# RG-LRU gate projections moved from fp32 matmuls to split hi/lo float32r products, with new operand buffers and a new handshake

A Trainium2 kernel in raw Bass, reviewed for correctness before it was run.

## The reference

~~~python
import jax, jax.numpy as jnp
from jax import lax
import numpy as np
D_MODEL = 1024
BATCH = 1
SEQ = 512
DEPTH = 1
DEC_BATCH = 8
DEC_SEQ = 4
PAST_LEN = 4096
PAGE_SIZE = 128
CHUNK = 128
D_A = D_MODEL
H_A = 4
DH_A = D_A // H_A
D_RNN = D_MODEL
H_B = 8
BLK_B = D_RNN // H_B
CONV_W = 4
LRU_C = 8.0
N_GROUPS = 4
E_PER_GROUP = 8
N_EXPERTS = N_GROUPS * E_PER_GROUP
D_EXPERT = 256
TOP_K_INNER = 2
EPS = 1e-6
D_IN = 2 * D_A + D_RNN + 2 * D_MODEL
SPLITS = (D_A, 2 * D_A, 2 * D_A + D_RNN, 2 * D_A + D_RNN + D_MODEL)
kernel_name = 'hybrid_gmlp_rglru_hmoe_step'
def rms_norm(x, g):
    xf = x.astype(jnp.float32)
    y = xf * lax.rsqrt(jnp.mean(xf * xf, axis=-1, keepdims=True) + EPS)
    return (y * g.astype(jnp.float32)).astype(x.dtype)
def layer_norm(x, g, b):
    xf = x.astype(jnp.float32)
    xc = xf - jnp.mean(xf, axis=-1, keepdims=True)
    var = jnp.mean(xc * xc, axis=-1, keepdims=True)
    return (xc * lax.rsqrt(var + EPS) * g.astype(jnp.float32) + b.astype(jnp.float32)).astype(x.dtype)
def chunk_spatial_gating(u, v, w_s, b_s):
    n, s, _ = v.shape
    n_chunks = -(-s // CHUNK)
    pad = n_chunks * CHUNK - s
    vc = jnp.pad(v, ((0, 0), (0, pad), (0, 0))).reshape(n, n_chunks, CHUNK, H_A, DH_A)
    causal = jnp.tril(jnp.ones((CHUNK, CHUNK), dtype=bool))
    w = jnp.where(causal, w_s, jnp.zeros_like(w_s)).astype(v.dtype)
    z = jnp.einsum('hts,bcshk->bcthk', w, vc) + jnp.transpose(b_s).astype(v.dtype)[None, None, :, :, None]
    z = z.reshape(n, n_chunks * CHUNK, D_A)[:, :s]
    return u * z
def causal_depthwise_conv(x, buf, w, b):
    s = x.shape[1]
    xp = jnp.concatenate([buf.astype(x.dtype), x], axis=1)
    y = b.astype(x.dtype) + xp[:, 0:s] * w[0]
    for k in range(1, CONV_W):
        y = y + xp[:, k:k + s] * w[k]
    return y, xp[:, s:]
def block_diag_linear(x, w, b):
    xb = x.reshape(x.shape[:-1] + (H_B, BLK_B))
    y = jnp.einsum('bshi,hij->bshj', xb, w) + b
    return y.reshape(x.shape)
def rg_lru(x, h0, lam, w_a, b_a, w_x, b_x):
    r = jax.nn.sigmoid(block_diag_linear(x, w_a, b_a)).astype(jnp.float32)
    i = jax.nn.sigmoid(block_diag_linear(x, w_x, b_x))
    log_a = -LRU_C * r * jax.nn.softplus(-lam.astype(jnp.float32))
    a = jnp.exp(log_a)
    mult = jnp.sqrt(-jnp.expm1(2.0 * log_a))
    if h0 is None:
        mult = mult.at[:, 0].set(1.0)
    bt = mult * (i * x).astype(jnp.float32)
    if h0 is not None:
        bt = bt.at[:, 0].add(a[:, 0] * h0.astype(jnp.float32))
    def combine(left, right):
        a1, b1 = left
        a2, b2 = right
        return a1 * a2, a2 * b1 + b2
    _, h = lax.associative_scan(combine, (a, bt), axis=1)
    return h.astype(x.dtype), h[:, -1].astype(x.dtype)
def mixer_sublayer(x, h0, conv_buf, norm_g, w_in, ln_g, ln_b, w_s, b_s, conv_w, conv_b,
                   lam, w_a, b_a, w_x, b_x, w_out):
    s = x.shape[1]
    xn = rms_norm(x, norm_g)
    proj = xn @ w_in
    u, v, xr, g_a, g_b = jnp.split(proj, SPLITS, axis=-1)
    u = jax.nn.gelu(u)
    v = layer_norm(jax.nn.gelu(v), ln_g, ln_b)
    y_a = chunk_spatial_gating(u, v, w_s, b_s)
    if conv_buf is None:
        conv_buf = jnp.zeros((x.shape[0], CONV_W - 1, D_RNN), x.dtype)
    xc, new_buf = causal_depthwise_conv(xr, conv_buf, conv_w, conv_b)
    y_b, h_last = rg_lru(xc, h0, lam, w_a, b_a, w_x, b_x)
    merged = jax.nn.sigmoid(g_a) * y_a + jax.nn.sigmoid(g_b) * y_b
    v_rows = v[:, ((s - 1) // CHUNK) * CHUNK:]
    return x + merged @ w_out, h_last, new_buf, v_rows
def hier_moe(x, w_rg, b_rg, w_re, b_re, w_gate, w_up, w_down):
    shp = x.shape
    xf = x.reshape(-1, D_MODEL)
    pg = jax.nn.softmax((xf @ w_rg + b_rg).astype(jnp.float32), axis=-1)
    pg_top, g_idx = lax.top_k(pg, 1)
    e_logits = (xf @ w_re + b_re).astype(jnp.float32).reshape(-1, N_GROUPS, E_PER_GROUP)
    e_in = jnp.take_along_axis(e_logits, g_idx[:, :, None], axis=1)[:, 0]
    pe = jax.nn.softmax(e_in, axis=-1)
    pe_top, e_idx = lax.top_k(pe, TOP_K_INNER)
    w = pg_top * pe_top / jnp.sum(pe_top, axis=-1, keepdims=True)
    expert = g_idx * E_PER_GROUP + e_idx
    gates = jnp.sum(jax.nn.one_hot(expert, N_EXPERTS, dtype=jnp.float32) * w[..., None], axis=1)
    h = jax.nn.silu(jnp.einsum('td,edf->tef', xf, w_gate)) * jnp.einsum('td,edf->tef', xf, w_up)
    h = h * gates.astype(h.dtype)[..., None]
    y = jnp.einsum('tef,efd->td', h, w_down)
    return y.reshape(shp)
def setup_inputs(seed: int = 0) -> dict:
    key = jax.random.key(seed)
    ks = jax.random.split(key, 32)
    f32 = jnp.float32
    nrm = lambda k, shape, scale: jax.random.normal(k, shape, f32) * scale
    a_c = jax.random.uniform(ks[10], (DEPTH, D_RNN), f32, 0.9, 0.999)
    a0 = a_c ** (1.0 / LRU_C)
    return {
        'x_prompt': nrm(ks[0], (BATCH, SEQ, D_MODEL), 1.0),
        'x_sample': nrm(ks[1], (DEC_BATCH, DEC_SEQ, D_MODEL), 1.0),
        'state_lru_h': nrm(ks[2], (DEPTH, DEC_BATCH, D_RNN), 0.5),
        'state_conv': nrm(ks[3], (DEPTH, DEC_BATCH, CONV_W - 1, D_RNN), 1.0),
        'norm1': 1.0 + nrm(ks[4], (DEPTH, D_MODEL), 0.05),
        'w_in': nrm(ks[5], (DEPTH, D_MODEL, D_IN), D_MODEL ** -0.5),
        'ln_g': 1.0 + nrm(ks[6], (DEPTH, D_A), 0.05),
        'ln_b': nrm(ks[7], (DEPTH, D_A), 0.05),
        'w_s': nrm(ks[8], (DEPTH, H_A, CHUNK, CHUNK), CHUNK ** -0.5),
        'b_s': 1.0 + nrm(ks[9], (DEPTH, H_A, CHUNK), 0.1),
        'conv_w': nrm(ks[11], (DEPTH, CONV_W, D_RNN), CONV_W ** -0.5),
        'conv_b': nrm(ks[12], (DEPTH, D_RNN), 0.02),
        'lru_lambda': jnp.log(a0) - jnp.log1p(-a0),
        'w_rg_a': nrm(ks[13], (DEPTH, H_B, BLK_B, BLK_B), BLK_B ** -0.5),
        'b_rg_a': nrm(ks[14], (DEPTH, H_B, BLK_B), 0.02),
        'w_rg_x': nrm(ks[15], (DEPTH, H_B, BLK_B, BLK_B), BLK_B ** -0.5),
        'b_rg_x': nrm(ks[16], (DEPTH, H_B, BLK_B), 0.02),
        'w_out': nrm(ks[17], (DEPTH, D_MODEL, D_MODEL), D_MODEL ** -0.5),
        'norm2': 1.0 + nrm(ks[18], (DEPTH, D_MODEL), 0.05),
        'w_route_group': nrm(ks[19], (DEPTH, D_MODEL, N_GROUPS), D_MODEL ** -0.5),
        'b_route_group': nrm(ks[20], (DEPTH, N_GROUPS), 0.01),
        'w_route_expert': nrm(ks[21], (DEPTH, D_MODEL, N_EXPERTS), D_MODEL ** -0.5),
        'b_route_expert': nrm(ks[22], (DEPTH, N_EXPERTS), 0.01),
        'w_gate': nrm(ks[23], (DEPTH, N_EXPERTS, D_MODEL, D_EXPERT), D_MODEL ** -0.5),
        'w_up': nrm(ks[24], (DEPTH, N_EXPERTS, D_MODEL, D_EXPERT), D_MODEL ** -0.5),
        'w_down': nrm(ks[25], (DEPTH, N_EXPERTS, D_EXPERT, D_MODEL), D_EXPERT ** -0.5),
        'norm_f': 1.0 + nrm(ks[26], (D_MODEL,), 0.05),
    }
def reference(x_prompt, x_sample, state_lru_h, state_conv, norm1, w_in, ln_g, ln_b, w_s, b_s,
              conv_w, conv_b, lru_lambda, w_rg_a, b_rg_a, w_rg_x, b_rg_x, w_out, norm2,
              w_route_group, b_route_group, w_route_expert, b_route_expert,
              w_gate, w_up, w_down, norm_f):
    yp, ys = x_prompt, x_sample
    hp, cp, vp, hs, cs, vs = [], [], [], [], [], []
    for l in range(DEPTH):
        mix_w = (norm1[l], w_in[l], ln_g[l], ln_b[l], w_s[l], b_s[l], conv_w[l], conv_b[l],
                 lru_lambda[l], w_rg_a[l], b_rg_a[l], w_rg_x[l], b_rg_x[l], w_out[l])
        moe_w = (w_route_group[l], b_route_group[l], w_route_expert[l], b_route_expert[l],
                 w_gate[l], w_up[l], w_down[l])
        yp, h, c, v = mixer_sublayer(yp, None, None, *mix_w)
        hp.append(h)
        cp.append(c)
        vp.append(v)
        ys, h, c, v = mixer_sublayer(ys, state_lru_h[l], state_conv[l], *mix_w)
        hs.append(h)
        cs.append(c)
        vs.append(v)
        yp = yp + hier_moe(rms_norm(yp, norm2[l]), *moe_w)
        ys = ys + hier_moe(rms_norm(ys, norm2[l]), *moe_w)
    yp = rms_norm(yp, norm_f)
    ys = rms_norm(ys, norm_f)
    return (yp, ys, jnp.stack(hp), jnp.stack(cp), jnp.stack(vp), jnp.stack(hs), jnp.stack(cs), jnp.stack(vs))
_drawn_inputs = setup_inputs
def setup_inputs(seed=0):
    import zlib
    import numpy as np
    out = dict(_drawn_inputs(seed))
    spreads = {}
    factors = {'b_rg_a': 5.34, 'b_rg_x': 5.368, 'b_route_group': 8.0, 'b_route_expert': 3.867}
    for name, (base, spread) in spreads.items():
        noise = np.random.default_rng([zlib.crc32(name.encode()), seed]).standard_normal(out[name].shape)
        drawn = base * np.exp(spread * noise) if base else spread * noise
        out[name] = __import__('jax').numpy.asarray(drawn.astype(out[name].dtype))
    for name, factor in factors.items():
        out[name] = (out[name] * factor).astype(out[name].dtype)
    return out
~~~

## The kernel before

This version passed the check below.

Parts that the change does not touch are left out, as marked.

~~~python
from contextlib import ExitStack
import concourse.bass as bass
from concourse import mybir
P = 128
D = 1024
KT = D // P
SEQ = 512
NT = SEQ // P
DB, DS = 8, 4
S = DB * DS
TA = SEQ + S
TILES = NT + 1
HEADS = 4
TAPS = 4
NG, EG = 4, 8
NE = NG * EG
NL = NG + NE
FE = 256
CAP = 64
PAIRS = NE // 2
MAXCHUNK = -(-TA // CAP)
EXTRA = 2 * TA // CAP
HEAD = 12
TAIL = PAIRS - HEAD
XC_ = EXTRA + TAIL
EPS = 1e-6
UNITS_V, UNITS_J, UNITS_O = 8, 32, 8
O_FIRST = UNITS_V + UNITS_J
STEPS = O_FIRST + 2 * UNITS_O
POS = (0, 1, 3, 4, 2)
ORDER_A = ((0, 0), (0, 1), (0, 2), (1, 0), (0, 3), (1, 1), (1, 2), (1, 3))
EARLY = range(O_FIRST + 2, O_FIRST + 5)
TILE_AT = (0, 1, 4, 2, 3)
GROUP_A, GROUP_B = (0, 3), (3, 5)
RAW = 4
OUTC = 36
LENGTHS = (0, 1, 2, 3, NT)
READ = (0, 1, NT, 2, 3)
(C_G1, C_W0, C_CB, C_LAM, C_BA, C_BX, C_H0, C_ST, C_G2, C_LG, C_LB) = (0, 1, 5, 6, 7, 8, 9, 17, 41, 42, 43)
NCH = 44
NOWHERE = 4096.0
ODD = 1024.0
MASKED = 1e30
FIRST = 1
# ... lines 45 to 49 left out
ALU = mybir.AluOpType
ACT = mybir.ActivationFunctionType
AX = mybir.AxisListType.X
GELU_K = 0.7978845608028654
GELU_C = 0.044715
class Steps:
# ... lines 56 to 61 left out
    def mark(self, ins):
        self.n += 1
        ins.then_inc(self.sem, 1)
        return self.base + self.n
    def upto(self, count):
        self.eng.wait_ge(self.sem, count)
    def enter(self, i, per, first=0):
        self.start, self.per = self.base + self.n - first * per, per
        self.base, self.n = self.start + i * per, 0
    def leave(self, times):
        assert self.n == self.per, (self.n, self.per)
        self.base, self.n = self.start + times * self.per, 0
def build(nc, x, wmix, wgate, chan, wst, bs, rows, wr, br, wmoe, y, vp, vs, st):
    xnd = nc.dram_tensor("xnd", (TA, D), F32, kind="Internal").ap()
    ytok = nc.dram_tensor("ytok", (2 * TA, D), F32, kind="Internal").ap()
    def at(name, offset, shape, dt=F32):
        return nc.alloc_sbuf_tensor_at(name, shape, dt, offset=BASE + offset)
    K = 1024
    BASE = -(-nc.sbuf_base // 64) * 64
    GU = KT * 512
    EW = GU + 2 * D
# ... lines 83 to 87 left out
    R_V = 161 * K
# ... lines 89 to 91 left out
    XRW = 3 + SEQ + DB * 7
    (XC, A, TR, TI, M, U, U1, GA) = [at(n, R_V + i * tw, [P, TA]) for i, n in
                                     enumerate(("xc", "a", "tr", "ti", "m", "u", "u1", "ga"))]
    XR = at("xr", R_V + 8 * tw, [P, XRW])
    R_M = 97 * K
# ... lines 97 to 105 left out
    R_W = 129 * K
# ... lines 107 to 111 left out
    R_T = 80 * K
# ... lines 113 to 122 left out
    R_E = R_W + 16 * K
# ... lines 124 to 128 left out
    hT = at("hT", R_E + 14 * K, [P, 2, P])
    top = [181 * K]
    def small(name, shape, dt=F32):
        size = 4
        for n in shape[1:]:
            size *= n
        t = at(name, top[0], shape, dt)
        top[0] += -(-size // 32) * 32
        return t
    ch = small("ch", [P, KT, NCH])
# ... lines 139 to 141 left out
    fold = small("fold", [P, S])
    late = top[0]
    wsT = small("wsT", [P, HEADS, P])
    bdiag = small("bdiag", [S, HEADS, S])
    bsh = small("bsh", [P, HEADS, P])
    gw = small("gw", [P, 2, P])
    xs = small("xs", [P, KT, S])
    sq = small("sq", [P, 4, S])
# ... lines 150 to 155 left out
    t8 = small("t8", [P, 5, KT])
    top[0] = max(top[0], late + 8 * K)
    xn2T = at("xn2T", late, [P, KT, 2 * P])
    poshx = at("poshx", late, [P, 2 * TILES, P], BF16)
    key17 = at("key17", late, [1, EXTRA, NE])
    colhx = at("colhx", late + 2560, [P, 2 * TILES, EXTRA], BF16)
    toksx = at("toksx", late + 2912, [P, 2, 2 * TILES, 2, EXTRA], BF16)
    c8 = at("c8", late + 4288, [P, NE, MAXCHUNK - 1])
    c10 = at("c10", late + 5312, [P, 2 * TILES, MAXCHUNK - 1])
    pickx = at("pickx", late + 5632, [P, 2 * TILES, NE])
    rskx = at("rskx", late + 6912, [P, 3, 2 * TILES, EXTRA], BF16)
    tok_at = at("tok_at", late, [P, TA])
    wlast = at("wlast", late + 2176, [P, TA])
    wtmp = at("wtmp", late + 4352, [P, TA])
    slot_at = at("slot_at", late + 6528, [P, 2])
    ms = small("ms", [P, KT, S])
    sp = small("sp", [P, 512])
    xsT = small("xsT", [P, KT, S])
    so = small("so", [P, KT, OUTC])
    wrt = small("wrt", [P, KT, NL])
    brt = small("brt", [P, NL])
    ss = small("ss", [P, TILES])
    rstd = small("rstd", [P, TILES])
    ssa = small("ssa", [P, TILES])
    lg = small("lg", [P, TILES, NL])
    r4 = small("r4", [P, TILES, NG])
    oh = small("oh", [P, TILES, NG])
    r1 = small("r1", [P, 8, TILES])
    key = small("key", [P, TILES, NE])
    ohe = small("ohe", [P, 2, TILES, NE])
    mcnt = small("mcnt", [P, TILES, NE], BF16)
    cum = small("cum", [P, TILES + 1, NE], BF16)
    onesb = small("onesb", [P, P], BF16)
    upperb = small("upperb", [P, P], BF16)
    tokc = small("tokc", [P, 2, 2, 2, TILES], BF16)
    first = small("first", [P, NE])
    iota = small("iota", [P, P])
    slots = small("slots", [P, P])
    tokv = small("tokv", [P, 2, 2, TILES])
    gate = small("gate", [P, 2, TILES])
    T2 = 2 * TILES
    rk = small("rk", [P, 2, TILES])
    (rkx, chk, bx, posx) = [small(n, [P, T2]) for n in ("rkx", "chk", "bx", "posx")]
    caps = small("caps", [P, MAXCHUNK - 1])
    xcnt = small("xcnt", [P, 3, NE])
    cnt17 = small("cnt17", [1, EXTRA])
    rsp = small("rsp", [P, 3, TILES], BF16)
    rsr = small("rsr", [P, TILES])
    rt = small("rt", [P, PAIRS])
# ... lines 205 to 214 left out
    WH, WL = (wh[:, 0, :], wh[:, 1, :], wh2[:]), (wl[:, 0, :], wl[:, 1, :], wl2[:])
    assert BASE + top[0] <= nc.sbuf_usable_end, top[0] / K
    with ExitStack() as ctx:
        ps = ctx.enter_context(nc.psum_tensor("ps", [P, 8, 512], F32))
        def sem(name):
            return ctx.enter_context(nc.semaphore(name))
# ... lines 221 to 225 left out
        last_in = [sem("last_in0"), sem("last_in1")]
        gw_in = sem("gw_in")
        xres_in = [sem("xres_in_a"), sem("xres_in_b")]
        bd_in = sem("bd_in")
# ... lines 230 to 256 left out
        v_gelu = sem("v_gelu")
        v_ready = sem("v_ready")
        z_mm = sem("z_mm")
        z_ready = sem("z_ready")
        sproj = sem("sproj")
        sproj_sb = sem("sproj_sb")
        sproj_T = sem("sproj_T")
        sq_sb = sem("sq_sb")
        xr_ev = sem("xr_ev")
        u_ev = sem("u_ev")
        ga_ev = sem("ga_ev")
        gb_ev = sem("gb_ev")
        u_sq = sem("u_sq")
        u_poly = sem("u_poly")
        u_tanh = sem("u_tanh")
        u_free = sem("u_free")
        conv_done = sem("conv_done")
        gates_mm = sem("gates_mm")
        gates_ev = sem("gates_ev")
        a_ready = sem("a_ready")
        m_poly = sem("m_poly")
        m_sqrt = sem("m_sqrt")
        ya_done = sem("ya_done")
        merged = sem("merged")
        x1_ready = sem("x1_ready")
        n2_ms = sem("n2_ms")
        n2_sq = sem("n2_sq")
        n2_rt = sem("n2_rt")
        xn2_ready = sem("xn2_ready")
        xn2T_mm = sem("xn2T_mm")
        xT2_sb = [sem("xT2_act"), sem("xT2_dve")]
        rows_mm = sem("rows_mm")
        last_tile = sem("last_tile")
        xT2_mm = sem("xT2_mm")
        lg_mm = sem("lg_mm")
        ex_in = sem("ex_in")
        ex_out = sem("ex_out")
# ... lines 294 to 334 left out
        NCONST = 16 * 8
        def v_banks(half):
            return ([0, 1, 2, 3], 4, 6) if half == 0 else ([5, 7, 0, 1], 2, 3)
        O_BANKS = ((0, 1), (2, 5))
        O_ROWS = (6, 7)
# ... lines 340 to 342 left out
        TB = (5, 7, 4, 6, 5, 7, 4, 6)
        PARTS = ((0, GU // 2), (GU // 2, GU), (GU, EW))
        LAST_PARTS = (*PARTS[:2], (GU, GU + D), (GU + D, EW))
        ZB = (4, 5, 2, 3)
        LAST_BANK = (0, 2, 6, 0)
        LGB, TABB, TOTB, WARMB = (3, 3, 3, 3, 1), 0, 5, 2
        RKB = {GROUP_A: 7, GROUP_B: 2}
# ... lines 350 to 356 left out
        def _(sp_):
# ... lines 358 to 391 left out
            def next_units(j):
                for p in range(4):
                    e.wait_ge(lo_ready, j * 4 + (8 + p + 1))
                    e.sem_inc(held, 1)
                    e.wait_ge(sproj, j + 1)
                    e.sem_inc(held, 1)
                    e.dma_start(raw[:, p, :, :], wmix[bass.ds(j * 4 + (12 + p), 1)].rearrange("a p k c -> (a p) k c")).then_inc(raw_in[p], 16)
            next_units(0)
# ... lines 400 to 410 left out
            def residual_in(p):
                t = TILE_AT[p]
                e.dma_start(x1[0:rowsof(t), t, :], xp_tiles[t]).then_inc(xres_in[p >= GROUP_B[0]], 16)
            def row_out(p, count):
                t = TILE_AT[p]
                e.wait_ge(x1_ready, count)
                e.dma_start(xnd[t * P:t * P + rowsof(t), :], x1[0:rowsof(t), t, :]).then_inc(xn_stored, 16)
            step_in(44)
# ... lines 419 to 443 left out
            expert(2, 1, 5)
            def refill(q, count, number):
                for part, used in enumerate((gu_half, gu_mm, pair_mm)):
                    lo, hi = PARTS[part]
                    e.wait_ge(used, count)
                    e.sem_inc(held, 1)
                    for s in range(2):
                        e.dma_start(wslot[q][s][:, lo:hi], wmoe[bass.ds(number + s, 1), :, lo:hi].rearrange(
# ... lines 452 to 456 left out
            nx = e.value_load(nxi[0:1, 0:1], min_val=0, max_val=EXTRA)
            def further(count, m):
                ex = e.value_load(nxi[0:1, bass.ds(m + 1, 1)], min_val=0, max_val=NE - 1)
                for part, used in enumerate((gu_half, gu_mm, pair_mm)):
                    lo, hi = PARTS[part]
                    e.wait_ge(used, count)
                    e.sem_inc(held, 1)
                    e.dma_start(wslot[0][0][:, lo:hi], wmoe[bass.ds(ex, 1), :, lo:hi].rearrange(
                        "a p c -> (a p) c")).then_inc(part_in[part][0][0], 16)
# ... lines 466 to 473 left out
            for part, used in enumerate((gu_half, gu_mm, pair_mm, None)):
                lo, hi = LAST_PARTS[part]
                if used is not None:
                    e.wait_ge(used, nx + (HEAD + 1))
                    e.sem_inc(held, 1)
                for s in range(2):
                    e.dma_start(wslot[1][s][:, lo:hi], wmoe[NE - 2 + s][:, lo:hi]).then_inc(
                        part_in[part][1][s] if part < 3 else last_in[s], 16)
            e.wait_ge(pair_mm, nx + (PAIRS - 2))
            e.sem_inc(held, 1)
            e.dma_start(nf[:], rows[2:3, :].broadcast_to([P, D])).then_inc(const_in, 16)
            e.wait_ge(y_out, nx * 16 + 16 * PAIRS)
            e.sem_inc(held, 1)
            for t in READ:
                r = rowsof(t)
# ... lines 489 to 496 left out
        def _(g):
# ... lines 498 to 522 left out
            g.memset(cum[:, 0, :].rearrange("p (e a) -> p e a", a=2)[:, :, 1:2], ODD / P).then_inc(masks, 1)
            g.dma_start(gw[:], wgate[0]).then_inc(gw_in, 16)
            g.wait_ge(vo_ready, 4)
            g.dma_start(vp, vo[:, 0, :]).then_inc(v_stored, 16)
            g.dma_start(vs, vo[0:S, 1, :]).then_inc(v_stored, 16)
            with g.Fori(1, KT) as j:
                g.wait_ge(gates_mm, FIRST + j)
                g.dma_start(gw[:], wgate[bass.ds(j, 1)].rearrange("a p w c -> (a p) w c")).then_inc(gw_in, 16)
            g.wait_ge(unit_done, STEPS)
            def gather_at(offsets):
                g.indirect_dma_start(
                    out=xg[:, :], out_offset=None, in_=xnd,
                    in_offset=bass.IndirectOffsetOnAxis(ap=offsets, axis=0),
                    bounds_check=TA - 1, oob_is_err=False).then_inc(xg_in, 16)
            def gather(table, column, count):
                g.tensor_copy(colg[:], table[:, 0, column]).then_inc(colg_copied, 1)
                g.wait_ge(colg_copied, count)
                g.sem_inc(held, 1)
                gather_at(colg[:, 0:1])
            def scatter_at(offsets):
                g.indirect_dma_start(
                    out=ytok, out_offset=bass.IndirectOffsetOnAxis(ap=offsets, axis=0),
                    in_=yo[:, :], in_offset=None, bounds_check=2 * TA - 1, oob_is_err=False).then_inc(y_out, 16)
            def scatter(table, column, count):
                g.wait_ge(yo_sb, FIRST + count)
                g.sem_inc(held, 1)
                g.tensor_copy(coly[:], table[:, 1, column]).then_inc(coly_copied, 1)
                g.wait_ge(coly_copied, count)
                g.sem_inc(held, 1)
                scatter_at(coly[:, 0:1])
            g.wait_ge(xn_stored, 16 * TILES)
# ... lines 554 to 560 left out
            with g.Fori(0, HEAD - 2) as G:
                g.wait_ge(xgT_mm, FIRST + G + 2)
                g.sem_inc(held, 1)
                gather(idx, bass.ds(G + 2, 1), G + 2)
                scatter(idx, bass.ds(G, 1), G + 1)
# ... lines 566 to 571 left out
            with g.Fori(0, nx + (TAIL - 2)) as m:
                g.wait_ge(xgT_mm, FIRST + m + (HEAD + 2))
                g.sem_inc(held, 1)
                gather(idxx, bass.ds(m + 2, 1), m + (HEAD + 2))
                scatter(idxx, bass.ds(m, 1), m + (HEAD + 1))
# ... lines 577 to 580 left out
        def _(a):
            own = Steps(a, act_s)
            for first_one in (sproj_sb, xr_ev, u_ev, ga_ev, gates_ev, yo_sb, hT_sb):
                a.sem_inc(first_one, FIRST)
            def split_hi(n, slot, hslot, count):
                a.wait_ge(raw_in[slot], count)
                if n is not None and n >= 2:
                    a.wait_ge(unit_done, n - 1)
                a.activation(WH[hslot], raw[:, slot, :, :].rearrange("p k c -> p (k c)"),
# ... lines 590 to 631 left out
            with a.Fori(0, KT) as j:
# ... lines 633 to 639 left out
                split_hi(None, 2, 0, raw_count(0))
                a.wait_ge(conv_done, FIRST + j)
                a.activation(XR[:, 3:3 + SEQ], ps[:, 0, :], ACT.Copy).then_inc(xr_ev, 1)
                a.wait_ge(sproj_T, FIRST + j + 1)
# ... lines 644 to 660 left out
                a.activation(U1[:], U1[:], ACT.Tanh, scale=GELU_K).then_inc(u_tanh, 1)
                a.wait_ge(gates_mm, FIRST + j + 1)
                for w, T in ((0, TR), (1, TI)):
                    b = hb[:, bass.ds(j, 1), w]
# ... lines 665 to 677 left out
                a.activation(M[:], M[:], ACT.Sqrt).then_inc(m_sqrt, 1)
            def squares(h, p, count):
                t = TILE_AT[p]
                r = rowsof(t)
                a.wait_ge(x1_ready, count)
                a.wait_ge(n2_sq, count - 1)
                a.activation(junk2[0:r, 0:512], x1[0:r, t, h * 512:h * 512 + 512], ACT.Square,
                             accum_out=(ssa, ss)[h][0:r, p:p + 1]).then_inc(n2_sq, 1)
            def xT2_copy(count, k):
                a.wait_ge(xT2_mm, count)
                a.activation(xn2T[:, k:k + 2, :], ps[:, 6, :].rearrange("p (k c) -> p k c", k=2), ACT.Copy).then_inc(xT2_sb[0], 1)
            for m in range(2 * UNITS_O):
# ... lines 690 to 763 left out
        def _(d):
            own = Steps(d, dve_s)
            for first_one in (conv_done, ya_done, merged, xgT_sb, hm_ready):
                d.sem_inc(first_one, FIRST)
            def split_lo(hslot, slot, count):
                d.wait_ge(hi_ready, count)
                d.tensor_tensor(WL[hslot], raw[:, slot, :, :].rearrange("p k c -> p (k c)"),
                                WH[hslot].bitcast(F32), ALU.subtract).then_inc(lo_ready, 1)
            d.memset(ss[:], float(D)).then_inc(ss_ready, 1)
            def x_lo(t):
                for b in range(2):
                    d.wait_ge(xh_ready, 2 * t + b + 1)
                    part = slice(4 * b, 4 * b + 4), slice(t * P, t * P + P)
                    d.tensor_tensor(xl[:, part[0], part[1]], ps[:, TB[2 * t + b], :].rearrange("p (k c) -> p k c", k=4),
                                    xh[:, part[0], part[1]].bitcast(F32), ALU.subtract).then_inc(xl_ready, 1)
            d.wait_ge(g1_in, 16)
            for t in range(TILES):
# ... lines 781 to 822 left out
            def router_constants():
# ... lines 824 to 846 left out
                own.then(d.tensor_copy(hi_, tv))
                own.then(d.tensor_tensor(tokc[:, 1].rearrange("p y s t -> p (y s t)"), tv, hi_, ALU.subtract))
                own.then(d.tensor_tensor(wrt[:], wrt[:], ch[:, :, C_G2:C_G2 + 1].broadcast_to([P, KT, NL]), ALU.mult))
                d.memset(eps[:], EPS)
# ... lines 851 to 861 left out
                r = rowsof(t)
                d.wait_ge(v_gelu, TILES + t + 1)
                own.then(d.bn_stats(bnst[0:r, t, 1, :], v[0:r, t, 512:1024]))
                i = d.bn_aggr(bnag[0:r, t, :], bnst[0:r, t, :, :])
            own.then(i)
            d.tensor_scalar(ss[:], bnag[:, :, 1], EPS, None, ALU.add).then_inc(ms_ready, 1)
            d.wait_ge(sq_ready, 2 * TILES + 1)
            own.then(d.reciprocal(rstd[:], rstd[:]))
            for t in range(TILES):
                r = rowsof(t)
                d.tensor_scalar(v[0:r, t, :], v[0:r, t, :], bnag[0:r, t, 0:1], rstd[0:r, t:t + 1],
                                ALU.subtract, ALU.mult).then_inc(v_ready, 1)
            split_lo(0, 2, UNITS_V + 3)
            own.then(d.memset(XR[:, 0:3], 0.0))
            xrs = XR[:, 3 + SEQ:XRW].rearrange("p (b s) -> p b s", b=DB)
            smp = lambda t: t[:, SEQ:TA].rearrange("p (b s) -> p b s", b=DB)
            def early_lo(n):
                split_lo(split_at(n), n % RAW, n + 1)
            def convolution(j):
                col = lambda c, n=1: ch[:, bass.ds(j, 1), c:c + n].rearrange("p a c -> p (a c)")
                d.wait_ge(gates_mm, FIRST + j)
                own.then(d.tensor_copy(xrs[:, :, 0:3], col(C_ST, 24).rearrange("p (b s) -> p b s", b=DB)))
                d.wait_ge(xr_ev, FIRST + j * 2 + 2)
                own.then(d.tensor_scalar(XC[:, 0:SEQ], XR[:, 3:3 + SEQ], col(C_W0 + 3), col(C_CB), ALU.mult, ALU.add))
                own.then(d.tensor_scalar(smp(XC), xrs[:, :, 3:7], col(C_W0 + 3), col(C_CB), ALU.mult, ALU.add))
                for t in range(3):
                    own.then(d.scalar_tensor_tensor(out=XC[:, 0:SEQ], in0=XR[:, t:t + SEQ], scalar=col(C_W0 + t),
                                                    in1=XC[:, 0:SEQ], op0=ALU.mult, op1=ALU.add))
                    i = d.scalar_tensor_tensor(out=smp(XC), in0=xrs[:, :, t:t + 4], scalar=col(C_W0 + t),
                                               in1=smp(XC), op0=ALU.mult, op1=ALU.add)
                    if t < 2:
                        own.then(i)
                own.then(i)
                sj = so[:, bass.ds(j, 1), :].rearrange("p a c -> p (a c)")
                d.tensor_copy(sj[:, 9:12], XR[:, SEQ:SEQ + 3])
                d.tensor_copy(sj[:, 12:36].rearrange("p (b s) -> p b s", b=DB), xrs[:, :, 4:7]).then_inc(conv_done, 1)
            def channel(j, last):
                col = lambda c, n=1: ch[:, bass.ds(j, 1), c:c + n].rearrange("p a c -> p (a c)")
                sj = so[:, bass.ds(j, 1), :].rearrange("p a c -> p (a c)")
                n0 = UNITS_V
                d.wait_ge(u_sq, j + 1)
                own.then(d.tensor_scalar(U1[:], U1[:], GELU_C, 1.0, ALU.mult, ALU.add))
                d.tensor_tensor(U1[:], U1[:], U[:], ALU.mult).then_inc(u_poly, 1)
                split_lo(0, 0, j * 4 + (n0 + 5))
                d.wait_ge(u_tanh, j + 1)
                own.then(d.scalar_tensor_tensor(out=U1[:], in0=U1[:], scalar=1.0, in1=U[:], op0=ALU.add, op1=ALU.mult))
                d.tensor_tensor(U1[:], U1[:], zT[:, bass.ds(j, 1), :].rearrange("p a t -> p (a t)"), ALU.mult).then_inc(u_free, 1)
                d.wait_ge(u_free, j + 1)
                d.wait_ge(ga_ev, FIRST + j * 2 + 2)
                d.scalar_tensor_tensor(out=GA[:], in0=GA[:], scalar=1.0, in1=U1[:], op0=ALU.add, op1=ALU.mult).then_inc(ya_done, 1)
                d.wait_ge(a_ready, j * 3 + 3)
                d.scalar_tensor_tensor(out=M[:], in0=M[:], scalar=1.0, in1=TR[:], op0=ALU.add, op1=ALU.mult).then_inc(m_poly, 1)
                own.then(d.scalar_tensor_tensor(out=TI[:], in0=TI[:], scalar=1.0, in1=XC[:], op0=ALU.add, op1=ALU.mult))
                split_lo(1, 1, j * 4 + (n0 + 6))
                d.wait_ge(m_sqrt, j + 1)
                own.then(d.memset(M[:, 0:1], 1.0))
                own.then(d.scalar_tensor_tensor(out=TI[:], in0=TI[:], scalar=0.5, in1=M[:], op0=ALU.mult, op1=ALU.mult))
                own.then(d.tensor_tensor(TR[:, 0:DB], smp(A)[:, :, 0], col(C_H0, DB), ALU.mult))
                own.then(d.tensor_tensor(smp(TI)[:, :, 0], smp(TI)[:, :, 0], TR[:, 0:DB], ALU.add))
                own.then(d.memset(smp(A)[:, :, 0], 0.0))
                if last:
                    early_lo(EARLY[0])
                own.then(d.tensor_tensor_scan(XC[:], A[:], TI[:], 0.0, ALU.mult, ALU.add))
                own.then(d.tensor_copy(sj[:, 0:1], XC[:, SEQ - 1:SEQ]))
                own.then(d.tensor_copy(sj[:, 1:9], smp(XC)[:, :, DS - 1]))
                if last:
                    early_lo(EARLY[1])
                d.wait_ge(gb_ev, j * 2 + 2)
                own.then(d.scalar_tensor_tensor(out=M[:, 0:SEQ], in0=ps[:, 3, :], scalar=1.0, in1=XC[:, 0:SEQ],
                                                op0=ALU.add, op1=ALU.mult))
                own.then(d.scalar_tensor_tensor(out=M[:, SEQ:TA], in0=gbs[:], scalar=1.0, in1=XC[:, SEQ:TA],
                                                op0=ALU.add, op1=ALU.mult))
                own.then(d.tensor_tensor(M[:], M[:], GA[:], ALU.add))
                d.wait_ge(v_stored, 32)
                own.then(d.tensor_copy(mh[:, bass.ds(j, 1), :].rearrange("p a t -> p (a t)"), M[:, 0:SEQ]))
                own.then(d.tensor_copy(ms[:, bass.ds(j, 1), :].rearrange("p a t -> p (a t)"), M[:, SEQ:TA]))
                d.tensor_tensor(ml[:, bass.ds(j, 1), :].rearrange("p a t -> p (a t)"), M[:, 0:SEQ],
                                mh[:, bass.ds(j, 1), :].rearrange("p a t -> p (a t)").bitcast(F32),
                                ALU.subtract).then_inc(merged, 1)
                if last:
                    early_lo(EARLY[2])
                else:
                    split_lo(0, 2, j * 4 + (n0 + 7))
            convolution(0)
            d.wait_ge(bt_ready, KT)
            for j in range(KT):
                d.wait_ge(z_mm, j + 1)
                d.scalar_tensor_tensor(
                    out=zT[:, j, 0:SEQ].rearrange("p (c t) -> p c t", c=NT),
                    in0=ps[:, ZB[j % 4], :].rearrange("p (c t) -> p c t", c=NT), scalar=hln[:, j, 0:1],
                    in1=bterm[:, j:j + 1, :].broadcast_to([P, NT, P]), op0=ALU.mult, op1=ALU.add).then_inc(z_ready, 1)
            for j in range(KT):
                d.wait_ge(z_mm, KT + 1)
                d.scalar_tensor_tensor(
                    out=zT[:, j, SEQ:TA].rearrange("p (b s) -> p b s", b=DB),
                    in0=ps[:, ZB[0], j * S:(j + 1) * S].rearrange("p (b s) -> p b s", b=DB), scalar=hln[:, j, 0:1],
                    in1=bterm[:, j:j + 1, 0:DS].broadcast_to([P, DB, DS]), op0=ALU.mult, op1=ALU.add).then_inc(z_ready, 1)
            split_lo(1, 3, UNITS_V + 4)
            d.wait_ge(v_ready, 1 + TILES)
            d.tensor_tensor(vo[:, 0, :], v[:, NT - 1, :], lng[:], ALU.mult).then_inc(vo_ready, 1)
            d.tensor_tensor(vo[0:S, 1, :], v[0:S, NT, :], lng[0:S, :], ALU.mult).then_inc(vo_ready, 1)
            d.wait_ge(vo_ready, 2)
            d.tensor_tensor(vo[:, 0, :], vo[:, 0, :], lnb[:], ALU.add).then_inc(vo_ready, 1)
            d.tensor_tensor(vo[0:S, 1, :], vo[0:S, 1, :], lnb[0:S, :], ALU.add).then_inc(vo_ready, 1)
            channel(0, False)
            with d.Fori(1, KT - 1) as j:
                own.enter(j, 25, 1)
                convolution(j)
                split_lo(1, 3, j * 4 + (UNITS_V + 4))
                channel(j, False)
                own.leave(KT - 1)
            convolution(KT - 1)
            split_lo(1, 3, (KT - 1) * 4 + UNITS_V + 4)
            channel(KT - 1, True)
            def add_rows(half, p, bank):
                t = TILE_AT[p]
                c = slice(half * 512, half * 512 + 512)
                r = rowsof(t)
                d.scalar_tensor_tensor(out=x1[0:r, t, c], in0=ps[0:r, bank, :], scalar=0.5, in1=x1[0:r, t, c],
                                       op0=ALU.mult, op1=ALU.add).then_inc(x1_ready, 1)
            def xT2_copy(count, bank, k):
                d.wait_ge(xT2_mm, count)
                d.tensor_copy(xn2T[:, k:k + 2, :], ps[:, bank, :].rearrange("p (k c) -> p k c", k=2)).then_inc(xT2_sb[1], 1)
            def bc2(t, n):
                return t.rearrange("p s (t a) -> p s t a", a=1).broadcast_to([P, t.shape[1], t.shape[2], n])
# ... lines 987 to 994 left out
            def route_groups(a, b):
# ... lines 996 to 1000 left out
                first_max(oh[:, a:b, :], lg[:, a:b, 0:NG], a, b, r1[:, 0, a:b], NG, ALU.not_equal)
                d.tensor_tensor(r4[:, a:b, :], lg[:, a:b, 0:NG], bc(r1[:, 0, a:b], NG), ALU.subtract).then_inc(ex_in, 1)
                own.then(d.scalar_tensor_tensor(
                    out=lg[:, a:b, NG:NL].rearrange("p t (g e) -> p t g e", e=EG),
# ... lines 1005 to 1012 left out
            def route_count(a, b):
# ... lines 1014 to 1024 left out
                own.upto(own.base + own.n)
                d.sem_inc(cnt_in, 1)
            def route_columns(a, b):
                pairs = ohe[:, :, a:b, :].rearrange("p s t (e h) -> p s t e h", h=2)
# ... lines 1029 to 1033 left out
            def rstd_parts(a, b):
                own.then(d.tensor_copy(rsp[:, 0, a:b], rstd[:, a:b]))
                own.then(d.tensor_tensor(rsr[:, a:b], rstd[:, a:b], rsp[:, 0, a:b], ALU.subtract))
                own.then(d.tensor_copy(rsp[:, 1, a:b], rsr[:, a:b]))
                own.then(d.tensor_tensor(rsp[:, 2, a:b], rsr[:, a:b], rsp[:, 1, a:b], ALU.subtract))
            def rstd_columns(a, b):
                for part in range(3):
# ... lines 1041 to 1053 left out
            for m in range(2 * UNITS_O):
# ... lines 1055 to 1072 left out
                if m == 12:
# ... lines 1074 to 1076 left out
                    add_rows(0, 4, O_BANKS[0][1])
                if m < 2 * UNITS_O - 2 and n + 2 not in EARLY:
                    split_lo(split_at(n + 2), (n + 2) % RAW, n + 3)
                if m == 7:
# ... lines 1081 to 1127 left out
            route_slots(*GROUP_B, 1)
            d.tensor_tensor(r1[:, 2, :], r1[:, 5, :], r1[:, 4, :], ALU.subtract).then_inc(ex_in, 1)
            d.wait_ge(tab_mm, 1)
            d.tensor_scalar(idx[:].rearrange("p y c -> p (y c)"), ps[:, TABB, 0:2 * PAIRS], -1.0, NOWHERE,
# ... lines 1132 to 1146 left out
            def extra_tables():
# ... lines 1148 to 1150 left out
                own.then(d.tensor_tensor_scan(xcnt[:, 1, :], ones[:, 0:NE], xcnt[:, 0, :], 0.0, ALU.mult, ALU.add))
                own.then(d.tensor_tensor(xcnt[:, 2, :], xcnt[:, 1, :], xcnt[:, 0, :], ALU.subtract))
                own.then(d.tensor_copy(nxi[0:1, 0:1], xcnt[0:1, 1, NE - 1:NE]))
                own.then(d.tensor_tensor(key17[0:1], xcnt[0:1, 1:2, :].broadcast_to([1, EXTRA, NE]),
# ... lines 1155 to 1261 left out
        def _(pe):
            for first_one in (sproj_T, gates_mm, xgT_mm):
                pe.sem_inc(first_one, FIRST)
            def keep_warm(n, bank, of):
                for _ in range(n):
                    pe.matmul(ps[:, bank, :], of[:], row(of[:], 4), start=True, stop=True)
            def product(out, sh, sl, mh_, ml_, start, stop):
                pe.matmul(out, sh, mh_, start=start, stop=False)
                pe.matmul(out, sl, mh_, start=False, stop=False)
# ... lines 1271 to 1278 left out
            def v_rows(half, before, after_unit):
                banks, sbank, fbank = v_banks(half)
                for u in range(4):
# ... lines 1282 to 1286 left out
                    for t in range(NT):
                        before(u, t)
                        for kk in range(2):
                            k = 2 * u + kk
                            c = slice(kk * 512, kk * 512 + 512)
                            tok = slice(t * P, t * P + P)
                            last = product(ps[:, banks[t], :], xh[:, k, tok], xl[:, k, tok], wh[:, n % 2, c], wl[:, n % 2, c],
                                           k == 0, k == KT - 1)
                    before(u, NT)
                    last.then_inc(unit_done, 1)
                    after_unit(u)
            def fold_rows(bank, count):
                pe.wait_ge(vsum, count)
                pe.matmul(ps[0:S, bank, :], fold[:], sp[:], start=True, stop=True).then_inc(vfold, 1)
            def nothing(*_):
# ... lines 1302 to 1362 left out
            def channel_tile(j, z_here):
# ... lines 1364 to 1371 left out
                for p, freed in enumerate((xr_ev, u_ev, ga_ev, None)):
                    pe.wait_ge(hi_ready, j * 4 + (UNITS_V + p + 1))
                    pe.wait_ge(lo_ready, j * 4 + (UNITS_V + p + 1))
                    if z_here and p < 2:
                        pe.wait_ge(v_gelu, 2 * TILES - 2 + p)
                    if freed is not None:
                        pe.wait_ge(freed, FIRST + j * 2)
                    else:
                        pe.wait_ge(merged, FIRST + j)
                    for k in range(KT):
                        c = slice(k * P, k * P + P)
                        i = product(ps[:, p, :], wh[:, p % 2, c], wl[:, p % 2, c], xh[:, k, :], xl[:, k, :], k == 0, k == KT - 1)
                    i.then_inc(unit_done, 1)
                    if p == 1 and z_here:
                        z_mixing()
                    if p == 0:
                        pe.wait_ge(sproj_sb, FIRST + j + 1)
                        pe.wait_ge(gates_ev, FIRST + j * 4)
                        for u in range(4):
                            i = pe.matmul(ps[:, 7, u * S:(u + 1) * S], sp[:, u * P:(u + 1) * P], fold[:], start=True, stop=True)
                        i.then_inc(sproj_T, 1)
                    if p == 2:
                        pe.wait_ge(conv_done, FIRST + j + 1)
                        pe.wait_ge(gw_in, j * 16 + 16)
                        pe.wait_ge(sq_sb, j + 1)
                        pe.wait_ge(z_ready, 2 * KT)
                        pe.wait_ge(gates_ev, FIRST + j * 4)
                        for w in range(2):
                            pe.matmul(ps[:, 4 + w, :], gw[:, w, :], XC[:, 0:SEQ], start=True, stop=True)
                            i = pe.matmul(ps[:, 7, (4 + w) * S:(5 + w) * S], gw[:, w, :], XC[:, SEQ:TA], start=True, stop=True)
                        i.then_inc(gates_mm, 1)
            channel_tile(0, True)
            with pe.Fori(1, KT) as j:
                channel_tile(j, False)
            def o_unit(n, group, half, u, before):
                pe.wait_ge(hi_ready, n + 1)
                pe.wait_ge(lo_ready, n + 1)
                before(half, u)
                if group == 0 and u % 2:
                    other = O_FIRST + ORDER_A.index((half, u - 1))
                    sample_rows((other % RAW, n % RAW), u, O_ROWS[half], ms)
                for i, t in enumerate(((0, 1), (2, 3))[group]):
                    tok = slice(t * P, t * P + P)
                    for kk in range(2):
                        k = 2 * u + kk
                        c = slice(kk * 512, kk * 512 + 512)
                        last = product(ps[:, O_BANKS[half][i], :], mh[:, k, tok], ml[:, k, tok], WH[split_at(n)][:, c], WL[split_at(n)][:, c],
                                       k == 0, k == KT - 1)
                    if n == STEPS - 1 and i == 0:
                        last.then_inc(last_tile, 1)
                last.then_inc(unit_done, 1)
            def a_before(half, u):
                pe.wait_ge(merged, FIRST + 2 * u + 2)
# ... lines 1425 to 1557 left out
            def pair(G, q, weights_in, next_rows):
# ... lines 1559 to 1585 left out
                for f in range(2):
                    if f == 1 and not next_rows:
                        for s in halves:
                            pe.wait_ge(last_in[s], 16)
# ... lines 1590 to 1642 left out
_INS = ["x", "wmix", "wgate", "chan", "wst", "bs", "rows", "wr", "br", "wmoe"]
_OUTS = [("y", (TA, D)), ("vp", (P, D)), ("vs", (S, D)), ("st", (P, KT, OUTC))]
# ... lines 1645 to 1670 left out
def kernel(**inputs):
# ... lines 1672 to 1677 left out
    for name in _INS:
        a = _np.ascontiguousarray(laid[name])
        arrays[f"in_{name}"] = a
        args.append(nc.dram_tensor(f"in_{name}", a.shape, mybir.dt.from_np(a.dtype), kind="ExternalInput").ap())
    for name, shape in _OUTS:
        args.append(nc.dram_tensor(f"out_{name}", shape, F32, kind="ExternalOutput").ap())
# ... lines 1684 to 1691 left out
~~~

## The change

The prompt part of the two block-diagonal gate products is computed as a three-term hi/lo product in float32r, as other large products already are, instead of by plain fp32 matmuls. The Vector engine splits the gate weights into `gwh`/`gwl` one channel tile ahead and splits the convolution output into `xch`/`xcl`. To save SBUF, the four buffers are laid over memory that belongs to other phases: the router's scratch, and the region at `late`. A new semaphore `xc_ready` lets TensorE start the gates as soon as the parts are ready, without waiting for the state copies behind `conv_done`.

~~~diff
--- before.py
+++ after.py
@@ -177,13 +177,19 @@
     ss = small("ss", [P, TILES])
     rstd = small("rstd", [P, TILES])
     ssa = small("ssa", [P, TILES])
     lg = small("lg", [P, TILES, NL])
+    router = top[0]
     r4 = small("r4", [P, TILES, NG])
     oh = small("oh", [P, TILES, NG])
     r1 = small("r1", [P, 8, TILES])
     key = small("key", [P, TILES, NE])
     ohe = small("ohe", [P, 2, TILES, NE])
+    gwh = at("gwh", router, [P, 2, P], F32R)
+    gwl = at("gwl", router + K, [P, 2, P], F32R)
+    assert top[0] >= router + 2 * K
+    xch = at("xch", late, [P, SEQ], F32R)
+    xcl = at("xcl", late + 2 * K, [P, SEQ], F32R)
     mcnt = small("mcnt", [P, TILES, NE], BF16)
     cum = small("cum", [P, TILES + 1, NE], BF16)
     onesb = small("onesb", [P, P], BF16)
     upperb = small("upperb", [P, P], BF16)
@@ -271,8 +277,9 @@
         u_tanh = sem("u_tanh")
         u_free = sem("u_free")
         conv_done = sem("conv_done")
         gates_mm = sem("gates_mm")
+        xc_ready = sem("xc_ready")
         gates_ev = sem("gates_ev")
         a_ready = sem("a_ready")
         m_poly = sem("m_poly")
         m_sqrt = sem("m_sqrt")
@@ -876,8 +883,13 @@
             xrs = XR[:, 3 + SEQ:XRW].rearrange("p (b s) -> p b s", b=DB)
             smp = lambda t: t[:, SEQ:TA].rearrange("p (b s) -> p b s", b=DB)
             def early_lo(n):
                 split_lo(split_at(n), n % RAW, n + 1)
+            def gate_parts(j, count):
+                d.wait_ge(gates_mm, FIRST + j)
+                d.wait_ge(gw_in, count)
+                own.then(d.tensor_copy(gwh[:], gw[:]))
+                own.then(d.tensor_tensor(gwl[:], gw[:], gwh[:].bitcast(F32), ALU.subtract))
             def convolution(j):
                 col = lambda c, n=1: ch[:, bass.ds(j, 1), c:c + n].rearrange("p a c -> p (a c)")
                 d.wait_ge(gates_mm, FIRST + j)
                 own.then(d.tensor_copy(xrs[:, :, 0:3], col(C_ST, 24).rearrange("p (b s) -> p b s", b=DB)))
@@ -891,8 +903,11 @@
                                                in1=smp(XC), op0=ALU.mult, op1=ALU.add)
                     if t < 2:
                         own.then(i)
                 own.then(i)
+                own.then(d.tensor_copy(xch[:], XC[:, 0:SEQ]))
+                own.then(d.tensor_tensor(xcl[:], XC[:, 0:SEQ], xch[:].bitcast(F32), ALU.subtract))
+                d.sem_inc(xc_ready, 1)
                 sj = so[:, bass.ds(j, 1), :].rearrange("p a c -> p (a c)")
                 d.tensor_copy(sj[:, 9:12], XR[:, SEQ:SEQ + 3])
                 d.tensor_copy(sj[:, 12:36].rearrange("p (b s) -> p b s", b=DB), xrs[:, :, 4:7]).then_inc(conv_done, 1)
             def channel(j, last):
@@ -912,8 +927,10 @@
                 d.wait_ge(a_ready, j * 3 + 3)
                 d.scalar_tensor_tensor(out=M[:], in0=M[:], scalar=1.0, in1=TR[:], op0=ALU.add, op1=ALU.mult).then_inc(m_poly, 1)
                 own.then(d.scalar_tensor_tensor(out=TI[:], in0=TI[:], scalar=1.0, in1=XC[:], op0=ALU.add, op1=ALU.mult))
                 split_lo(1, 1, j * 4 + (n0 + 6))
+                if not last:
+                    gate_parts(j + 1, j * 16 + 32)
                 d.wait_ge(m_sqrt, j + 1)
                 own.then(d.memset(M[:, 0:1], 1.0))
                 own.then(d.scalar_tensor_tensor(out=TI[:], in0=TI[:], scalar=0.5, in1=M[:], op0=ALU.mult, op1=ALU.mult))
                 own.then(d.tensor_tensor(TR[:, 0:DB], smp(A)[:, :, 0], col(C_H0, DB), ALU.mult))
@@ -941,8 +958,9 @@
                 if last:
                     early_lo(EARLY[2])
                 else:
                     split_lo(0, 2, j * 4 + (n0 + 7))
+            gate_parts(0, 16)
             convolution(0)
             d.wait_ge(bt_ready, KT)
             for j in range(KT):
                 d.wait_ge(z_mm, j + 1)
@@ -964,9 +982,9 @@
             d.tensor_tensor(vo[:, 0, :], vo[:, 0, :], lnb[:], ALU.add).then_inc(vo_ready, 1)
             d.tensor_tensor(vo[0:S, 1, :], vo[0:S, 1, :], lnb[0:S, :], ALU.add).then_inc(vo_ready, 1)
             channel(0, False)
             with d.Fori(1, KT - 1) as j:
-                own.enter(j, 25, 1)
+                own.enter(j, 29, 1)
                 convolution(j)
                 split_lo(1, 3, j * 4 + (UNITS_V + 4))
                 channel(j, False)
                 own.leave(KT - 1)
@@ -1390,15 +1408,15 @@
                         for u in range(4):
                             i = pe.matmul(ps[:, 7, u * S:(u + 1) * S], sp[:, u * P:(u + 1) * P], fold[:], start=True, stop=True)
                         i.then_inc(sproj_T, 1)
                     if p == 2:
-                        pe.wait_ge(conv_done, FIRST + j + 1)
+                        pe.wait_ge(xc_ready, j + 1)
                         pe.wait_ge(gw_in, j * 16 + 16)
                         pe.wait_ge(sq_sb, j + 1)
                         pe.wait_ge(z_ready, 2 * KT)
                         pe.wait_ge(gates_ev, FIRST + j * 4)
                         for w in range(2):
-                            pe.matmul(ps[:, 4 + w, :], gw[:, w, :], XC[:, 0:SEQ], start=True, stop=True)
+                            product(ps[:, 4 + w, :], gwh[:, w, :], gwl[:, w, :], xch[:], xcl[:], True, True)
                             i = pe.matmul(ps[:, 7, (4 + w) * S:(5 + w) * S], gw[:, w, :], XC[:, SEQ:TA], start=True, stop=True)
                         i.then_inc(gates_mm, 1)
             channel_tile(0, True)
             with pe.Fori(1, KT) as j:
~~~

## The check

The check is the build for the chip, then a run in the instruction-level simulator with its race detector on. The run must end, and the outputs must be finite and agree with the reference within bounds. The ways it can end:

A. it passes
B. a data race: two accesses to the same memory (SBUF, PSUM or DRAM) that nothing orders, a PSUM bank conflict among them
C. a semaphore race: a wait that different increments can meet, or an increment or clear that is not ordered with a wait and can change what the wait sees
D. deadlock or hang: instructions wait on each other for ever, whether the build finds the cycle, the simulator stops, or the run times out
E. NaN or inf turns up in an output or on the way
F. wrong values: finite, but they differ from the reference by more than the check allows
G. a read of memory that was never written or still holds another tile's data, or an access out of bounds
H. the build refuses the kernel: no space, an operand or instruction that the hardware rules do not allow, or a check of the builder such as low-precision accumulation
I. the chip stops the program with an error

## The review, before the run

**Placement of `xch`/`xcl` (highest risk).** `late = top[0]` is taken just before `wsT`, `bdiag`, `bsh` and `gw` are allocated.
- `wsT` is 4·128·4 = 2048 bytes per partition, at late+0 to 2048. `xch` (`at("xch", late, [P, SEQ], F32R)`) covers exactly those bytes.
- `bdiag` takes 512 bytes (2048 to 2560) and `bsh` takes 2048 (2560 to 4608). `xcl`, at late+2048 to 4096, covers all of `bdiag` and the first 1536 bytes of `bsh`.
- `gw` starts at late+4608 and is not touched.

The existing tenants of `late` (`xn2T`, `poshx`, `tok_at` and others) look like post-channel data, from their names and uses. The new ones are written once per channel tile, starting with tile 0.

For tile 0, TensorE runs `channel_tile(0, True)`: the p=0 unit, the `sproj_T` matmuls, the p=1 unit, then `if p == 1 and z_here: z_mixing()`. The body of `z_mixing` is not shown. It feeds `z_mm`, and by name, shape and role `wsT` holds its prompt mixing matrices and `bdiag` its sample ones.

The Vector engine runs `gate_parts(0, 16)`, then `convolution(0)`, and only afterwards `d.wait_ge(bt_ready, KT)` and `d.wait_ge(z_mm, j + 1)`. Inside `convolution(0)` the only waits on other engines are `gates_mm >= FIRST + 0`, met by the preload, and `xr_ev >= FIRST + 2`. The second needs only the p=0 results and the sample transpose.

So `own.then(d.tensor_copy(xch[:], XC[:, 0:SEQ]))` can run while TensorE is still in the p=1 product or reading `wsT` in `z_mixing`. The `xcl` write meets `bdiag` the same way. TensorE's `pe.wait_ge(z_ready, 2 * KT)` protects the later gate matmuls, not this earlier write. `v_ready` orders `v` into the mixing and says nothing about `wsT` staying intact.

The engines synchronise only through semaphores (the Trainium skill, "Trainium Architecture — The Big Picture"), and no `z_mm` wait precedes the write. This is a write-after-read hazard without an edge. If the write lands first, z is also wrong. Later tiles are safe, because `gates_mm` for tile 0 follows the mixing in TensorE order. The place that deserves least trust is the first `xch`/`xcl` write.

**`gwh`/`gwl`.** `r4` through `ohe` take 96+96+160+640+1280 = 2272 bytes, so the 2048 fit. Their visible users come in routing, after the channels. An early initialisation in hidden lines would matter, but none is visible. Rewrites wait `gates_mm >= FIRST + j + 1`, after TensorE's reads of tile j.

**`gw` reload.** Pool overwrites `gw` after `gates_mm`. The split's reads precede `xc_ready`, which precedes the gate matmuls, so they are ordered. `gate_parts(j + 1, j*16 + 32)` needs loads 0 to j+1, which is 16·(j+2). That load depends on `gates_mm` and on the earlier `vo_ready`, so no cycle forms.

**`xc_ready`.** There is one increment per convolution, eight in total, against `j + 1`. It follows `own.then` on both split writes, so the operands have landed. Rewrites of `xch` wait `gates_mm >= FIRST + j`. ACT still waits on `conv_done` itself before it reuses `XR`. The state copies precede later Vector work in the same in-order queue.

**`Steps` count.** Two marks are added in `convolution` and two in `gate_parts`: 25 + 4 = 29. The loop makes six trips and `leave(KT - 1)` lands on the right base.

**PSUM and numerics.** Banks 4 and 5 hold one closed accumulation group each. The fp32 sample matmuls go to bank 7. `gates_ev` and `z_ready` free the banks. The hi/lo construction matches `mh`/`ml`, and dropping lo·lo is already accepted elsewhere. Shapes (128 stationary columns, 512 moving) fit one bank.

**Build.** The new tensors use fixed offsets inside allocated space. Operand dtypes match the existing split products.

Chances: A 6%, B 79%, C 2%, D 2%, E 1%, F 7%, G 1%, H 2%, I 0%.

Forecast: B

## The result

The version failed with a data race.

~~~text
RaceCondition: Single-core race (core 0)
WRITE(xch_147) without proper synchronization with prior op READ(wsT_104) which is PE instruction #323, but this WRITE is only synchronized with PE instructions through #291.
Prior Instruction I-2882 :  PE Matmult out=[dt.float32@ps_set+2944:[[4096, 128], [1, 128]]] in=[dt.float32@wsT_104_set:[[512, 128], [1, 128]], dt.float32@v_58_set+3200:[[5120, 128], [1, 128]]] start_tensor_calc=True stop_tensor_calc=True tile_size=(128, 128) tile_position=(0, 0)  update:S[z_mm]++1
Current Instruction I-1609 : DVE TensorCopy wait:S[dve_s]>=70 out=[dt.float32r@xch_147_set:[[512, 128], [1, 512]]] in=[dt.float32@xc_60_set:[[544, 128], [1, 512]]]  update:S[dve_s]++1
~~~

## The repair

A later version passed the same check. Against the failing version:

~~~diff
--- before.py
+++ after.py
@@ -883,36 +883,38 @@
             xrs = XR[:, 3 + SEQ:XRW].rearrange("p (b s) -> p b s", b=DB)
             smp = lambda t: t[:, SEQ:TA].rearrange("p (b s) -> p b s", b=DB)
             def early_lo(n):
                 split_lo(split_at(n), n % RAW, n + 1)
             def gate_parts(j, count):
                 d.wait_ge(gates_mm, FIRST + j)
                 d.wait_ge(gw_in, count)
                 own.then(d.tensor_copy(gwh[:], gw[:]))
                 own.then(d.tensor_tensor(gwl[:], gw[:], gwh[:].bitcast(F32), ALU.subtract))
+            def input_parts():
+                own.then(d.tensor_copy(xch[:], XC[:, 0:SEQ]))
+                d.tensor_tensor(xcl[:], XC[:, 0:SEQ], xch[:].bitcast(F32), ALU.subtract).then_inc(xc_ready, 1)
             def convolution(j):
                 col = lambda c, n=1: ch[:, bass.ds(j, 1), c:c + n].rearrange("p a c -> p (a c)")
                 d.wait_ge(gates_mm, FIRST + j)
                 own.then(d.tensor_copy(xrs[:, :, 0:3], col(C_ST, 24).rearrange("p (b s) -> p b s", b=DB)))
                 d.wait_ge(xr_ev, FIRST + j * 2 + 2)
                 own.then(d.tensor_scalar(XC[:, 0:SEQ], XR[:, 3:3 + SEQ], col(C_W0 + 3), col(C_CB), ALU.mult, ALU.add))
                 own.then(d.tensor_scalar(smp(XC), xrs[:, :, 3:7], col(C_W0 + 3), col(C_CB), ALU.mult, ALU.add))
                 for t in range(3):
                     own.then(d.scalar_tensor_tensor(out=XC[:, 0:SEQ], in0=XR[:, t:t + SEQ], scalar=col(C_W0 + t),
                                                     in1=XC[:, 0:SEQ], op0=ALU.mult, op1=ALU.add))
                     i = d.scalar_tensor_tensor(out=smp(XC), in0=xrs[:, :, t:t + 4], scalar=col(C_W0 + t),
                                                in1=smp(XC), op0=ALU.mult, op1=ALU.add)
                     if t < 2:
                         own.then(i)
                 own.then(i)
-                own.then(d.tensor_copy(xch[:], XC[:, 0:SEQ]))
-                own.then(d.tensor_tensor(xcl[:], XC[:, 0:SEQ], xch[:].bitcast(F32), ALU.subtract))
-                d.sem_inc(xc_ready, 1)
+                if not isinstance(j, int) or j:
+                    input_parts()
                 sj = so[:, bass.ds(j, 1), :].rearrange("p a c -> p (a c)")
                 d.tensor_copy(sj[:, 9:12], XR[:, SEQ:SEQ + 3])
                 d.tensor_copy(sj[:, 12:36].rearrange("p (b s) -> p b s", b=DB), xrs[:, :, 4:7]).then_inc(conv_done, 1)
             def channel(j, last):
                 col = lambda c, n=1: ch[:, bass.ds(j, 1), c:c + n].rearrange("p a c -> p (a c)")
                 sj = so[:, bass.ds(j, 1), :].rearrange("p a c -> p (a c)")
                 n0 = UNITS_V
                 d.wait_ge(u_sq, j + 1)
                 own.then(d.tensor_scalar(U1[:], U1[:], GELU_C, 1.0, ALU.mult, ALU.add))
@@ -968,28 +970,29 @@
                     out=zT[:, j, 0:SEQ].rearrange("p (c t) -> p c t", c=NT),
                     in0=ps[:, ZB[j % 4], :].rearrange("p (c t) -> p c t", c=NT), scalar=hln[:, j, 0:1],
                     in1=bterm[:, j:j + 1, :].broadcast_to([P, NT, P]), op0=ALU.mult, op1=ALU.add).then_inc(z_ready, 1)
             for j in range(KT):
                 d.wait_ge(z_mm, KT + 1)
                 d.scalar_tensor_tensor(
                     out=zT[:, j, SEQ:TA].rearrange("p (b s) -> p b s", b=DB),
                     in0=ps[:, ZB[0], j * S:(j + 1) * S].rearrange("p (b s) -> p b s", b=DB), scalar=hln[:, j, 0:1],
                     in1=bterm[:, j:j + 1, 0:DS].broadcast_to([P, DB, DS]), op0=ALU.mult, op1=ALU.add).then_inc(z_ready, 1)
+            input_parts()
             split_lo(1, 3, UNITS_V + 4)
             d.wait_ge(v_ready, 1 + TILES)
             d.tensor_tensor(vo[:, 0, :], v[:, NT - 1, :], lng[:], ALU.mult).then_inc(vo_ready, 1)
             d.tensor_tensor(vo[0:S, 1, :], v[0:S, NT, :], lng[0:S, :], ALU.mult).then_inc(vo_ready, 1)
             d.wait_ge(vo_ready, 2)
             d.tensor_tensor(vo[:, 0, :], vo[:, 0, :], lnb[:], ALU.add).then_inc(vo_ready, 1)
             d.tensor_tensor(vo[0:S, 1, :], vo[0:S, 1, :], lnb[0:S, :], ALU.add).then_inc(vo_ready, 1)
             channel(0, False)
             with d.Fori(1, KT - 1) as j:
-                own.enter(j, 29, 1)
+                own.enter(j, 28, 1)
                 convolution(j)
                 split_lo(1, 3, j * 4 + (UNITS_V + 4))
                 channel(j, False)
                 own.leave(KT - 1)
             convolution(KT - 1)
             split_lo(1, 3, (KT - 1) * 4 + UNITS_V + 4)
             channel(KT - 1, True)
             def add_rows(half, p, bank):
                 t = TILE_AT[p]
~~~

## Which parts matter

Each of these was run through the same check:

- only the part of the repair at lines 892 to 892 (from `def convolution(j):`) of the failing version: failed with a data race, as before
- only the part of the repair at lines 986 to 986 (from `own.enter(j, 29, 1)`) of the failing version: was refused by the build ("AssertionError: (29, 28) /   line 1702, in kernel: build(nc, *args) /   line 770, in build: @block.vector")
- the repair without its part at lines 907 to 909 (from `own.then(d.tensor_copy(xch[:], XC[:, 0:SEQ]))`) of the failing version: was refused by the build ("AssertionError: (29, 28) /   line 1706, in kernel: build(nc, *args) /   line 770, in build: @block.vector")
- the repair without its part at lines 977 to 977 (from `split_lo(1, 3, UNITS_V + 4)`) of the failing version: deadlocked ("DeadlockException: Deadlock detected! / simulate(): machine quiescent with 7 timeline(s) still parked — deadlock: /   core 0 I-1666: parked on SemWait { wait: SyncWait { sync_type: semaphore, id: 191, ant_name: Some("a_ready"), wait_mode: sem_ge_imm, wait_value: Some(3), wait_reg: None }, receive_overhead_ns: 7 }")
- the repair without its part at lines 986 to 986 (from `own.enter(j, 29, 1)`) of the failing version: was refused by the build ("AssertionError: (28, 29) /   line 1705, in kernel: build(nc, *args) /   line 770, in build: @block.vector")

## Why

**The overlap.** `wsT` is the first tensor allocated after `late = top[0]`. It holds 4·128 floats, or 2048 bytes per partition. The change places `xch = at("xch", late, [P, SEQ], F32R)`, 512 words, on those same 2048 bytes. `xcl` at `late + 2 * K` covers all of `bdiag` (512 bytes) and the first 1536 bytes of `bsh`.

**The order of events.** In `channel_tile(0, True)` TensorE runs the p = 0 product and the `sproj_T` matmuls. It then runs the p = 1 product, and only after that `if p == 1 and z_here: z_mixing()`. On the Vector engine, `convolution(0)` comes before `d.wait_ge(z_mm, j + 1)`. Its visible waits on other engines are `gates_mm` at `FIRST`, met by the preload, and `xr_ev` at `FIRST + 2`. Neither depends on `z_mixing`. So the copy into `xch` has no edge from the matmuls that read `wsT`.

**The message.** The reported read decodes as follows.
- Its output starts at `ps` element 2944 = 5·512 + 384, which is bank 5, last 128 columns. `ZB[1]` is 5.
- Its `v` offset is 3200 = 3·1024 + 128, which is token tile 3 and the second block of 128 channels.
- It is therefore the last chunk of z tile j = 1, and it increments `z_mm`.

It is PE instruction #323, while the `TensorCopy` into `xch` is ordered with PE only through #291. The copy waits only on the Vector engine's own `dve_s`.

**What cures it.** The repair skips the split inside `convolution` when `j` is the integer 0. It calls `input_parts()` after the two z loops. By then the Vector engine has passed `d.wait_ge(z_mm, KT + 1)`, so the z matmuls on `wsT` and `bdiag` are finished. This adds a true order rather than hiding the report. TensorE's gates already wait for `z_ready` at `2 * KT`, increments the z loops make, so the delay closes no cycle. Later tiles were ordered already: `convolution(1)` waits for `gates_mm` at `FIRST + 1`, which TensorE increments after `z_mixing`.

**What the runs of parts show.**
- Defining `input_parts` alone changes nothing: the race stays.
- Without the late call, the machine deadlocks. By the code, TensorE stands at `pe.wait_ge(xc_ready, j + 1)` for tile 0. The Vector engine stands later in its own code, in `channel(0, False)`, at `a_ready` ≥ 3, the wait that the message prints. By the visible code and names, `a_ready` follows ACT's wait for `gates_mm`, which TensorE raises only after its `xc_ready` wait. The next `xc_ready` increment lies in `convolution(1)`, behind the parked Vector engine.
- Keeping the inline split in `convolution` leaves 29 marks against 28, and the build refuses it.
- Changing the 29 to 28 alone, or leaving it out of the repair, is refused as well.

The 29 to 28 change has nothing to do with the race. It follows from `input_parts` putting the `xc_ready` increment on the `xcl` subtraction, which drops one `own` mark. Keeping the old marking and 29 while moving only tile 0's split should also work (not run).

**Not settled.** `xcl` over `bdiag` probably raced too, by the same reasoning, and was hidden behind the first report. `xcl` over `bsh` may have raced as well, if another engine reads `bsh` to make `bterm` and nothing earlier orders that read, because the wait for `bt_ready` also came after `convolution(0)`. Those readers lie in lines left out, and no run isolates either pair.

## On a chip

It can do harm on a chip: engines are ordered only by semaphores ("Trainium Architecture — The Big Picture"), so the Vector engine could overwrite the spatial-mixing weights before TensorE reads them, giving finite but wrong z values for the prompt. That rests on the code and that page; whether the real timing makes the write land first is not shown.

## The review in hindsight

The review forecast B and named the pair the tool reported, the first write of `xch` against the `wsT` reads in `z_mixing`. The deciding step was to compute the byte ranges from `late` and then read the Vector engine's program order: "Inside `convolution(0)` the only waits on other engines are `gates_mm >= FIRST + 0`, met by the preload, and `xr_ev >= FIRST + 2`." It also saw that `pe.wait_ge(z_ready, 2 * KT)` guards the gate matmuls and not the earlier write, and that later tiles are ordered through `gates_mm`.

One gap is real but small. The review computed that `xcl` covers 1536 bytes of `bsh` and then never followed that buffer. The visible `d.wait_ge(bt_ready, KT)` after `convolution(0)` suggested a possible further unordered pair, though its reader is in lines left out.

## What to carry to other kernels

When a new buffer is laid over memory that earlier tensors hold, list every other tenant by byte range and find the last accesses of the earlier ones, reads and writes, on each engine and by DMA. Then show waits, on the writing engine and before the first write, that cover those accesses, and check in the same way the tenants that come after the new buffer; the first trip needs its own proof, because here only the later tiles were ordered by the loop's handshake. When such a write is moved later, move its ready increment with it and check that no earlier wait of the same engine depends on the consumer: leaving out the late call here gave a deadlock.
